# A change to a kernel

A Trainium2 kernel in raw Bass. Each change is traced through the code before it is run; then its result is given, and at the end why.

## The inputs

From the reference program:

~~~python
D_MODEL = 1024
BATCH = 1
SEQ = 512
DEPTH = 1
D_MIX = D_MODEL
ATT_HEADS = 8
ATT_HEAD_DIM = 64
ATT_WIDTH = ATT_HEADS * ATT_HEAD_DIM
DILATED_PATTERNS = ((128, 1), (512, 4), (2048, 16))
Q_BLOCK = 128
ROPE_THETA = 10000.0
GLA_HEADS = 4
GLA_KEY_DIM = 64
GLA_VAL_DIM = 128
GLA_KEY_WIDTH = GLA_HEADS * GLA_KEY_DIM
GLA_VAL_WIDTH = GLA_HEADS * GLA_VAL_DIM
GLA_GATE_RANK = 16
GLA_GATE_NORMALIZER = 16.0
GLA_CHUNK = 64
IN_SPLITS = (ATT_WIDTH, ATT_WIDTH, ATT_WIDTH, GLA_KEY_WIDTH, GLA_KEY_WIDTH,
             GLA_VAL_WIDTH, GLA_VAL_WIDTH, GLA_GATE_RANK)
D_IN = sum(IN_SPLITS)
N_EXPERTS = 32
TOP_K = 4
D_FF = D_MODEL
SWIGLU_LIMIT = 7.0
SWIGLU_ALPHA = 1.702
MOE_BLOCK = 128
NORM_EPS = 1e-6
N_MOD = 6
CHUNK = 64
D_MIX_2 = D_MODEL
D_POOL = D_MIX_2 // 2
POOL_WINDOWS = (2, 4, 8, 16)
N_POOL_GROUPS = len(POOL_WINDOWS)
POOL_GROUP = D_POOL // N_POOL_GROUPS
D_RWKV = D_MIX_2 - D_POOL
RWKV_HEAD = 64
N_RWKV_HEADS = D_RWKV // RWKV_HEAD
DECAY_LORA = 64
def setup_inputs(seed=0):
    out = dict(first_inputs(seed))
    for name, value in second_inputs(seed + 1).items():
        if name != "x":
            out[name + "_2"] = value
    return out
def setup_inputs(seed=0):
    import zlib
    import numpy as np
    out = dict(_drawn_inputs(seed))
    spreads = {}
    factors = {'b_gate_up': 6.79,
     'b_down': 8.0,
     'g_post_ffn': 3.218,
     'pool_scale_2': 3.828,
     'a0_2': 3.377,
     'k_k_2': 7.205,
     'k_a_2': 2.739,
     'gn_gain_2': 3.206,
     'gn_bias_2': 7.855}
    for name, (base, spread) in spreads.items():
        noise = np.random.default_rng([zlib.crc32(name.encode()), seed]).standard_normal(out[name].shape)
        drawn = base * np.exp(spread * noise) if base else spread * noise
        out[name] = __import__('jax').numpy.asarray(drawn.astype(out[name].dtype))
    for name, factor in factors.items():
        out[name] = (out[name] * factor).astype(out[name].dtype)
    return out
~~~

## The kernel

This version passes the check below. Parts that the changes do not touch are left out, as marked.

~~~python
from contextlib import ExitStack
import numpy as np
import concourse.bass as bass
from concourse import mybir
F32 = mybir.dt.float32
F32R = mybir.dt.float32r
I32 = mybir.dt.int32
U32 = mybir.dt.uint32
ALU = mybir.AluOpType
ACT = mybir.ActivationFunctionType
AX = mybir.AxisListType
P = 128
S = 512
NT = S // P
D = 1024
KT = D // P
HA, DA = 8, 64
# ... lines 18 to 22 left out
NE, TOPK = 32, 4
SLOTS = 32
QUARTERS = 4
EXTRA = (S * TOPK) // (SLOTS + 1)
NBLK = NE + EXTRA
PLACES = -(-S // SLOTS)
CODES = NE * PLACES
LINE = 32
ENDS = 2 * P
TABLE = ENDS + NE + LINE
# ... lines 33 to 38 left out
PART = CHUNK // QUARTERS
# ... lines 40 to 97 left out
def count_constant():
    codes, inside = np.arange(CODES), np.arange(P) % SLOTS
    edges = np.arange(PLACES) * SLOTS
    m = np.concatenate([codes, inside, edges]).astype(np.float32)
    return np.ascontiguousarray(np.broadcast_to(m, (P, len(m))))
def token_constant():
    token = np.arange(S, dtype=np.float32).reshape(NT, P).T
    half = (np.arange(P) // SLOTS).astype(np.float32)
    return np.ascontiguousarray(np.concatenate([token, half[:, None]], 1))
def quarter_constant():
    i = np.arange(P)
    return np.ascontiguousarray((i[:, None] // SLOTS == i[None, :] // SLOTS).astype(np.float32))
# ... lines 110 to 115 left out
        self.sem, self.n = sem, 0
    def on(self, eng, open_still=0):
# ... lines 118 to 126 left out
        self.sb = lambda n, s, dt=F32, at=None: (at or ctx).enter_context(nc.sbuf_tensor(n, s, dt))
        self.sem = lambda n: ctx.enter_context(nc.semaphore(n))
# ... lines 129 to 137 left out
        def sem(name):
            own.append(self.nc.alloc_semaphore(name))
            return own[-1]
# ... lines 141 to 146 left out
def persistent(k):
    k.x = k.sb("x", [P, NT, D])
# ... lines 149 to 153 left out
def routing(k, scope):
# ... lines 155 to 161 left out
    k.table = k.sb("table", [1, TABLE], I32, at=scope)
# ... lines 163 to 166 left out
def stage_front(k, front):
    nc, d = k.nc, k.d
    k.gate2 = k.sb("gate2", [P, D], at=front)
    k.mod = k.sb("mod", [P, 4, D], at=front)
# ... lines 171 to 180 left out
    HEAD = D // WB
    ROWS = 4 * D // WB
# ... lines 183 to 187 left out
    with ExitStack() as ctx:
        sb = lambda n, s, dt=F32: k.sb(n, s, dt, at=ctx)
        sem = k.stage_semaphores(ctx)
# ... lines 191 to 195 left out
        gain = sb("gain", [P, D])
        table = sb("rope_table", [P, NT, 2, 2, DA // 2])
# ... lines 198 to 205 left out
        normed = lambda t: k.proj[:, t, D:2 * D]
        turned = lambda q: k.proj[:, q // 2, D_IN - D + q % 2 * S:D_IN - D + (q % 2 + 1) * S]
# ... lines 208 to 300 left out
        with nc.Block() as block:
            @block.sync
            def _(sp):
                sp.dma_start(col[:], d["cols_1"]).then_inc(col_in, 16)
                sp.dma_start(k.x[:], d["x"].rearrange("(t p) n -> p t n", p=P)).then_inc(x_in, 16)
                for n, (kind, j, part) in enumerate(items):
                    if (kind, j) == ("in", 3):
                        sp.dma_start(table[:], d["rope"]).then_inc(rope_in, 16)
# ... lines 309 to 331 left out
            def _(act):
                act.dma_start(k.sq[:], d["square"][:, 0:NSQ, :]).then_inc(sq_in, 16)
                act.wait_ge(mod_zero, 1)
                act.dma_start(flat(k.mod[0:1]), d["b_mod"][:, 2 * D:]).then_inc(bias_in, 16)
# ... lines 336 to 343 left out
                act.activation(rstd[:], sumsq[:], ACT.Sqrt, scale=1.0 / D,
# ... lines 345 to 418 left out
                for t in range(NT):
                    for half in range(2):
                        act.wait_ge(x_turned, 2 * t + half + 1)
                        out = k.proj[:, 2 * half:2 * half + 2, D_IN - D:].rearrange("p a (b s) -> p a b s", b=2)
# ... lines 423 to 452 left out
            def _(pe):
# ... lines 454 to 482 left out
                def project(j, qs=range(KT)):
# ... lines 484 to 486 left out
                    for t in range(NT):
# ... lines 488 to 490 left out
                        for q in qs:
                            if j == 0 and t == 0:
                                pe.wait_ge(hT_ready, q + 1)
                            for a, b in ((0, hi), (0, lo), (1, hi)):
                                mm = pe.matmul(k.bank(4 + t)[:, 0:w], hT[:, a, q, tt], b[:, q, :],
                                               start=(q == 0 and a == 0 and b is hi),
# ... lines 497 to 607 left out
            def _(dve):
# ... lines 609 to 617 left out
                def products(n, a, first):
                    kind, j, part = items[n]
                    arrived(dve, n)
                    for q in range(KT // 2):
                        w = rows_of(n, q)
                        c = silu_c[:, KT // 2 * part + q:KT // 2 * part + q + 1]
                        for side in range(2):
                            at = slice(side * WB // 2, (side + 1) * WB // 2)
                            if part == 0 and q == 0 and first is None:
# ... lines 627 to 633 left out
                    dve.sem_inc(products_done, 1)
                def scale_products(half):
                    for part in range(2):
                        products(items.index(("scale", half, part)), acc[:, half, :], None)
                    dve.sem_inc(scale_ready, 1)
                def row_products(b):
# ... lines 640 to 646 left out
                    dve.sem_inc(row_ready, 1)
# ... lines 648 to 682 left out
                def rotate(t):
                    dve.wait_ge(proj_done, 3 * NT + t + 1)
                    x = k.proj[:, t, 0:2 * S].rearrange("p (h two n) -> p h two n", two=2, n=DA // 2)
                    cs = [table[:, t, :, c, :].unsqueeze(2).broadcast_to([P, 2, HA, DA // 2]) for c in range(2)]
# ... lines 687 to 694 left out
                    dve.sem_inc(rope_done, 1)
# ... lines 696 to 738 left out
def mixers(k, front):
# ... lines 740 to 757 left out
    k.w_out = k.sb("w_out", [P, KT, D], at=front)
    k.w_out_in = k.sem("w_out_in")
    with ExitStack() as ctx:
        sb = lambda n, s, dt=F32: k.sb(n, s, dt, at=ctx)
        sem = k.stage_semaphores(ctx)
# ... lines 763 to 810 left out
        with nc.Block() as block:
            @block.sync
            def _(sp):
# ... lines 814 to 816 left out
                sp.dma_start(d["expert_rows"].rearrange("(b p) n -> p b n", p=SLOTS)[:, NE:, :],
                             zeros[0:SLOTS, :].unsqueeze(1).broadcast_to([SLOTS, EXTRA, D])).then_inc(zeros_out, 16)
# ... lines 819 to 1025 left out
def stage_router(k, front):
    nc, d = k.nc, k.d
    with ExitStack() as ctx:
        sb = lambda n, s, dt=F32: k.sb(n, s, dt, at=ctx)
        sem = k.stage_semaphores(ctx)
        turned = k.catT
        h2 = sb("h2", [P, NT, D])
        scaled = sb("scaled", [P, D])
        junk = sb("router_junk", [P, D])
# ... lines 1035 to 1051 left out
        units = sb("units", [P, NE, PLACES])
# ... lines 1053 to 1068 left out
        y_read = sem("y_read")
# ... lines 1070 to 1083 left out
        with nc.Block() as block:
# ... lines 1085 to 1100 left out
            def _(pe):
# ... lines 1102 to 1110 left out
                def project(t, half):
                    if t >= 2 and half == 0:
                        pe.wait_ge(y_read, t - 1)
# ... lines 1114 to 1177 left out
                pe.wait_ge(y_read, NT)
# ... lines 1179 to 1196 left out
            def _(act):
                def root(part, t):
                    chain(act.activation(rstd[:, part, t:t + 1], sumsq[:, part, t:t + 1], ACT.Sqrt,
                                         scale=1.0 / D, bias=k.eps[:, 0:1]))
# ... lines 1201 to 1206 left out
                def y_norm(t):
# ... lines 1208 to 1211 left out
                    act.sem_inc(y_sumsq, 1)
                def x_norm(t):
# ... lines 1214 to 1217 left out
                    act.sem_inc(x_sumsq, 1)
# ... lines 1219 to 1236 left out
            def _(dve):
                chain = k.dve_chain.on(dve)
                over_c = lambda ap: ap.unsqueeze(1).broadcast_to([P, TOPK, NE])
                def residual(t):
# ... lines 1241 to 1244 left out
                    dve.sem_inc(y_read, 1)
# ... lines 1246 to 1264 left out
                def find_slots(t):
# ... lines 1266 to 1269 left out
                    chain(dve.tensor_tensor(past[:, :, 1:], ranked[:, t, :].unsqueeze(2).broadcast_to(
                        [P, TOPK, PLACES - 1]), edges[:, 1:].unsqueeze(1).broadcast_to(
                        [P, TOPK, PLACES - 1]), ALU.is_ge))
                    chain(dve.tensor_reduce(k.place[:, t, :], past[:, :, 1:], AX.X, ALU.add))
                    dve.scalar_tensor_tensor(k.inside[:, t, :], k.place[:, t, :], -float(SLOTS), ranked[:, t, :],
                                             ALU.mult, ALU.add)
                    chain(dve.scalar_tensor_tensor(code[:, t, :], indexf[:, t, 0:TOPK], float(PLACES),
                                                   k.place[:, t, :], ALU.mult, ALU.add))
                    if t >= 2:
                        dve.wait_ge(slots_ps, t - 1)
                    for c in range(TOPK):
                        dve.tensor_scalar(at_slot[:, t % 2, c, :], insides, k.inside[:, t, c:c + 1], None,
                                          ALU.is_equal)
                        ins = dve.tensor_scalar(at_code[t % 2][:, c, :], codes, code[:, t, c:c + 1],
                                                token[:, t:t + 1], ALU.is_equal, ALU.mult)
                    ins.then_inc(onehots_ready, 1)
                dve.wait_ge(o_root, 1)
                chain(dve.reciprocal(k.o_sums[:], k.o_sums[:]))
                for t in range(NT):
                    o = k.cat[:, t, :].rearrange("p (h n) -> p h n", h=HG)
                    scale = k.o_sums[:, t * HG:(t + 1) * HG].unsqueeze(2).broadcast_to([P, HG, DV])
                    dve.tensor_tensor(o, o, scale, ALU.mult).then_inc(cat_ready, 1)
                dve.wait_ge(x_in, 16)
                residual(0)
                make_h2(0)
                residual(1)
                make_h2(1)
                residual(2)
                make_h2(2)
                dve.wait_ge(const_in, 64)
                choose(0)
                residual(3)
                choose(1)
                make_h2(3)
                find_slots(0)
                choose(2)
                find_slots(1)
                choose(3)
                find_slots(2)
                find_slots(3)
                dve.memset(ones[:], 1.0)
                dve.wait_ge(total_ps, 1)
                total = total_bank[:, 0:NE]
                chain(dve.tensor_tensor(units[:], total.unsqueeze(2).broadcast_to([P, NE, PLACES]),
                                        edges.unsqueeze(1).broadcast_to([P, NE, PLACES]), ALU.is_gt))
                chain(dve.tensor_reduce(cnt[:, 0, :], units[:], AX.X, ALU.add))
                chain(dve.tensor_scalar(cnt[:, 0, :], cnt[:, 0, :], 1.0, None, ALU.max))
                chain(dve.tensor_tensor_scan(cnt[:, 1, :], ones[:], cnt[:, 0, :], 0.0, ALU.mult, ALU.add))
                dve.tensor_tensor(k.base[:], cnt[:, 1, :], cnt[:, 0, :], ALU.subtract)
                chain(dve.tensor_tensor(cmp[:, 0, :], cnt[:, 1, :], token[:, 0:1].broadcast_to([P, NE]),
                                        ALU.is_le))
                dve.tensor_reduce(col[:, 0:1], cmp[:, 0, :], AX.X, ALU.add)
                chain(dve.tensor_tensor(cmp[:, 1, :], cmp[:, 0, :], cnt[:, 0, :], ALU.mult))
                chain(dve.tensor_reduce(col[:, 2:3], cmp[:, 1, :], AX.X, ALU.add))
                dve.tensor_scalar(col[:, 0:1], col[:, 0:1], float(NE - 1), None, ALU.min)
                chain(dve.tensor_tensor(col[:, 3:4], token[:, 0:1], col[:, 2:3], ALU.subtract))
                dve.tensor_scalar(unit_lane[:], insides, col[:, 0:1], None, ALU.is_equal)
                chain(dve.tensor_scalar(col[:, 3:4], col[:, 3:4], float(PLACES - 1), None, ALU.min))
                dve.scalar_tensor_tensor(col[:, 1:2], col[:, 0:1], float(PLACES), col[:, 3:4], ALU.mult, ALU.add
                                         ).then_inc(plan_ready, 1)
                dve.tensor_scalar(k.table[:, ENDS:ENDS + NE], cnt[0:1, 1, :], -1.0, None, ALU.add)
                dve.tensor_copy(k.table[:, TABLE - 1:TABLE], cnt[0:1, 1, NE - 1:NE])
                dve.tensor_scalar(k.table[:, TABLE - 2:TABLE - 1], cnt[0:1, 1, NE - 1:NE], -1.0, None, ALU.add)
                dve.wait_ge(slots_ps, NT)
                dve.tensor_scalar(k.slots[:], k.bank(2)[:, 0:CODES], float(QUARTERS), token[:, NT:NT + 1], ALU.mult,
                                  ALU.add)
                dve.wait_ge(plan_ps, 1)
                dve.tensor_copy(k.lane[:], k.bank(5)[:, 2 * P:3 * P])
                dve.tensor_copy(k.table[:, 0:2 * P], k.bank(5)[0:1, 0:2 * P])
BY_DVE = (0, 1, 3, 4, 6, 8, 9, 11)
BY_ACT = (2, 5, 7, 10)
BLOCKS = STAGED // 2
def stage_experts(k):
    nc, d = k.nc, k.d
    with ExitStack() as ctx:
        sb = lambda n, s, dt=F32: k.sb(n, s, dt, at=ctx)
        sem = k.stage_semaphores(ctx)
        staging = sb("staging", [P, STAGED * CHUNK])
        ring = sb("ring", [P, RING, CHUNK - PART])
        bias = sb("bias", [P, 2, PART], F32R)
# ... lines 1350 to 1355 stand in the diff
        glu = sb("glu", [P, GLU])
        hT = sb("hiddenT", [P, 2, P])
        y = sb("y_rows", [P, D // QUARTERS])
        gsum = sb("gsum", [P, LINE])
        raw_bias = ring[:, RING - 1, 0:PART]
        hidden = glu
        raw_in = k.raw_in
        bias_in = sem("bias_in")
        bias_set = sem("bias_set")
        bias_high = sem("bias_high")
        bias_ready = sem("bias_ready")
        quarter_in = sem("quarter_in")
        pick_ready = sem("pick_ready")
        pick_used = sem("pick_used")
# ... lines 1370 to 1375 stand in the diff
        dve_filled = sem("dve_filled")
        act_filled = sem("act_filled")
        chunk_done = sem("chunk_done")
        lin_ready = sem("lin_ready")
        glu_ready = sem("glu_ready")
        hidden_ready = sem("hidden_ready")
# ... lines 1382 to 1390 stand in the diff
        def units_on(eng):
            return eng.value_load(k.table[0:1, TABLE - 1:TABLE], min_val=NE, max_val=NBLK)
        def expert_on(eng, i):
            return eng.value_load(k.table[0:1, bass.ds(i, 1)], min_val=0, max_val=NE - 1)
        def after(eng, sem, n):
            if not isinstance(n, int) or n > 0:
                eng.wait_ge(sem, n)
        def staged(i, e, c, first, size):
            if isinstance(i, int) and i == 0 and c < EARLY:
                return k.early_slab(c)[:, first:first + size]
            at = (e * (CHUNKS // 2) + c // 2) % BLOCKS
            if isinstance(at, int):
                at = (2 * at + c % 2) * CHUNK + first
                return staging[:, at:at + size]
            return staging[:, bass.ds(at * (2 * CHUNK) + (c % 2 * CHUNK + first), size)]
        def own_slot(m):
            return staging[:, m * CHUNK:(m + 1) * CHUNK]
        def filled(eng, i, pos):
            if pos in BY_ACT:
                eng.wait_ge(act_filled, i * len(BY_ACT) + (BY_ACT.index(pos) + 1))
            else:
                eng.wait_ge(dve_filled, i * len(BY_DVE) + (BY_DVE.index(pos) + 1))
        def store_of(n):
            return d["expert_rows"][bass.ds(n, SLOTS), :].rearrange("r (c n) -> c r n", c=QUARTERS)
        with nc.Block() as block:
            @block.sync
            def _(sp):
                up = lambda e, q: d["w_gate_up"][(e * KT + q) * P:(e * KT + q + 1) * P, :]
                down = lambda e, m: d["w_down"][(e * 4 + m) * P:(e * 4 + m + 1) * P, :]
                def free(c, last):
                    if c < KT:
                        sp.wait_ge(chunk_done, last * CHUNKS + (c + 1))
                    else:
                        sp.wait_ge(chunk_done, last * CHUNKS + (CHUNKS + c + 1))
                def arrived(m):
                    sp.wait_ge(raw_in[m % STAGED], 16 * (m // STAGED + 1))
                    sp.sem_inc(chunk_in, 1)
                for c in range(QUARTERS):
                    sp.dma_start(raw_bias[c * NE:(c + 1) * NE, :], d["b_gate_up"][:, c * PART:(c + 1) * PART]
                                 ).then_inc(bias_in, 16)
                sp.dma_start(quarter[:], d["quarters"]).then_inc(quarter_in, 16)
                for m in range(EARLY - AHEAD):
                    arrived(m)
                for m in range(EARLY, NE * CHUNKS):
                    e, c = m // CHUNKS, m % CHUNKS
                    old = m - STAGED
                    if old >= 0:
                        if old % CHUNKS == 0 or old == 0:
                            of = old // CHUNKS
                            last = sp.value_load(k.table[0:1, ENDS + of:ENDS + of + 1], min_val=0, max_val=NBLK - 1)
                        free(old % CHUNKS, last)
                    sp.dma_start(staging[:, m % STAGED * CHUNK:(m % STAGED + 1) * CHUNK],
                                 up(e, c) if c < KT else down(e, c - KT)).then_inc(raw_in[m % STAGED], 16)
# ... lines 1444 to 1486 stand in the diff
                    mm.then_inc(rows_ps, 1)
                def add_bias(i):
                    pe.wait_ge(pick_ready, i + 1)
                    first = not (isinstance(i, int) and i == 0)
                    if first:
                        pe.wait_ge(lin_ready, i)
                        pe.wait_ge(glu_ready, i)
                    for part in range(2):
                        mm = pe.matmul(k.bank(0), pick[:], bias[:, part, :], start=first and part == 0,
                                       stop=not first and part == 1, skip_group_check=True)
                    mm.then_inc(pick_used, 1)
                def up(i, e, qs=range(KT)):
                    first = isinstance(i, int) and i == 0
                    for q in qs:
                        if q == 0:
                            pe.wait_ge(rowsT_ready, i + 1)
                        filled(pe, i, q)
                        row = slice(q // 2 * SLOTS, (q // 2 + 1) * SLOTS)
                        for c in range(QUARTERS):
                            w = ring[:, q % RING, (c - 1) * PART:c * PART] if c else staged(i, e, q, 0, PART)
                            mm = pe.matmul(k.bank(0)[c * SLOTS:(c + 1) * SLOTS, :], rowsT[:, q % 2, row], w,
                                           start=first and q == 0, stop=not first and q == KT - 1,
                                           skip_group_check=True)
                        mm.then_inc(chunk_done, 1)
                def turn_hidden(i):
                    pe.wait_ge(hidden_ready, i + 1)
                    after(pe, hT_ready, i)
                    for b in range(2):
                        mm = pe.transpose(k.bank(2)[:, b * P:(b + 1) * P], hidden[:, b * P:(b + 1) * P], ident)
                    mm.then_inc(turned_ps, 1)
                def down(n, i, e):
                    for m in range(4):
                        if m == 0:
                            pe.wait_ge(hT_ready, n + 1)
                            after(pe, y_read, n)
                        filled(pe, i, KT + m)
                        for b in range(2):
                            for c in range(QUARTERS):
                                w = (ring[:, (KT + m) % RING, (c - 1) * PART + b * GLU:(c - 1) * PART + (b + 1) * GLU] if c
                                     else staged(i, e, KT + m, b * GLU, GLU))
                                mm = pe.matmul(k.bank(4)[c * SLOTS:(c + 1) * SLOTS, 0:GLU],
                                               hT[:, b, m * SLOTS:(m + 1) * SLOTS], w,
                                               start=(m == 0 and b == 0), stop=(m == 3 and b == 1))
                        mm.then_inc(chunk_done, 1)
                turn_rows(0, y)
                up(0, 0, range(0, KT // 2))
                turn_rows(1)
                up(0, 0, range(KT // 2, KT))
                pe.wait_ge(bias_ready, 1)
                add_bias(0)
                pe.wait_ge(chunk_done, KT)
                pe.sem_inc(chunk_done, CHUNKS - KT)
                pe.wait_ge(settled, EARLY)
                turn_hidden(0)
                turn_rows(2)
                add_bias(1)
                with pe.Fori(1, units) as i:
                    up(i, expert_on(pe, i))
                    down(i - 1, i, expert_on(pe, i - 1))
                    turn_hidden(i)
                    turn_rows(i + 2)
                    add_bias(i + 1)
                end = pe.value_load(k.table[0:1, TABLE - 2:TABLE - 1], min_val=NE - 1, max_val=NBLK - 1)
                pe.wait_ge(chunk_done, units * CHUNKS)
                pe.sem_inc(chunk_done, KT)
                down(end, units, NE - 1)
            @block.scalar
            def _(act):
                units = units_on(act)
                def fill(i, e, pos):
                    act.wait_ge(chunk_in, e * CHUNKS + (pos + 1))
                    after(act, chunk_done, i * CHUNKS + (pos - RING + 1))
                    act.activation(ring[:, pos % RING, :], staged(i, e, pos, PART, CHUNK - PART), ACT.Copy
                                   ).then_inc(act_filled, 1)
                def gate(i):
                    act.wait_ge(lin_ready, i + 1)
                    after(act, turned_ps, i)
                    act.activation(glu[:], k.bank(0)[:, 0:GLU], ACT.Silu, scale=ALPHA).then_inc(glu_ready, 1)
                def hidden_turned(i):
                    act.wait_ge(turned_ps, i + 1)
                    act.wait_ge(chunk_done, i * CHUNKS + CHUNKS)
                    act.activation(hT[:].rearrange("p b n -> p (b n)"), k.bank(2)[:, 0:2 * P], ACT.Copy,
                                   scale=1.0 / ALPHA).then_inc(hT_ready, 1)
                def rows_turned(i, done):
                    act.wait_ge(rows_ps, i + 1)
                    after(act, chunk_done, done)
                    act.activation(rowsT[:].rearrange("p b n -> p (b n)"), k.bank(6)[:, 0:2 * P], ACT.Copy
# ... lines 1574 to 1582 stand in the diff
                act.activation(bias[:, 0, :], raw_bias, ACT.Copy).then_inc(bias_high, 1)
                fill(0, 0, 5)
                for m in (1, 3, 5):
                    act.wait_ge(chunk_done, m + 1)
                    act.activation(own_slot(m), k.early_slab(m), ACT.Copy).then_inc(settled, 1)
                fill(0, 0, 7)
                act.wait_ge(act_filled, 3)
                act.sem_inc(act_filled, 1)
                gate(0)
                rows_turned(1, KT)
                act.wait_ge(settled, EARLY)
                fill(1, expert_on(act, 1), 2)
                hidden_turned(0)
                with act.Fori(1, units) as i:
                    e = expert_on(act, i)
                    fill(i, e, 5)
                    fill(i, e, 7)
                    fill(i, expert_on(act, i - 1), 10)
                    gate(i)
# ... lines 1602 to 1607 stand in the diff
                fill(units, NE - 1, 10)
                act.wait_ge(gate_diff, 1)
# ... lines 1610 to 1615 stand in the diff
                units = units_on(dve)
                def fill(i, e, pos):
                    dve.wait_ge(chunk_in, e * CHUNKS + (pos + 1))
                    after(dve, chunk_done, i * CHUNKS + (pos - RING + 1))
                    dve.tensor_copy(ring[:, pos % RING, :], staged(i, e, pos, PART, CHUNK - PART)).then_inc(dve_filled, 1)
                def linear(i):
                    dve.wait_ge(chunk_done, i * CHUNKS + KT)
                    if isinstance(i, int):
                        dve.wait_ge(pick_used, 1)
                    else:
                        dve.wait_ge(hidden_ready, i)
                    dve.tensor_scalar(lin[:], k.bank(0)[:, GLU:PART], LIMIT + 1.0, 1.0 - LIMIT,
                                      ALU.min, ALU.max).then_inc(lin_ready, 1)
                def finish_hidden(i):
                    dve.wait_ge(glu_ready, i + 1)
                    dve.wait_ge(lin_ready, i + 1)
                    dve.scalar_tensor_tensor(hidden[:], glu[:], GLU_MAX, lin[:], ALU.min, ALU.mult
                                             ).then_inc(hidden_ready, 1)
                def pick_expert(i):
                    after(dve, pick_used, i)
                    dve.tensor_scalar(pick[:], quarter[:], k.lane[:, bass.ds(i, 1)], None, ALU.mult
                                      ).then_inc(pick_ready, 1)
                fill(0, 0, 0)
                fill(0, 0, 1)
                dve.wait_ge(bias_in, 64)
                dve.tensor_scalar(raw_bias[:, GLU:], raw_bias[:, GLU:], 1.0, None, ALU.add).then_inc(bias_set, 1)
                dve.wait_ge(quarter_in, 16)
                pick_expert(0)
                dve.wait_ge(bias_high, 1)
                dve.tensor_tensor(bias[:, 1, :], raw_bias, bias[:, 0, :].bitcast(F32), ALU.subtract
                                  ).then_inc(bias_ready, 1)
                dve.wait_ge(bias_ready, 1)
                fill(0, 0, 3)
                fill(0, 0, 4)
                for m in (0, 2, 4):
                    dve.wait_ge(chunk_done, m + 1)
                    dve.tensor_copy(own_slot(m), k.early_slab(m)).then_inc(settled, 1)
                fill(0, 0, 6)
                pick_expert(1)
                dve.wait_ge(dve_filled, 5)
                dve.sem_inc(dve_filled, 3)
                linear(0)
                finish_hidden(0)
                e = expert_on(dve, 1)
                dve.wait_ge(settled, EARLY)
                fill(1, e, 0)
                fill(1, e, 1)
                with dve.Fori(1, units) as i:
                    e = expert_on(dve, i)
                    fill(i, e, 3)
                    fill(i, e, 4)
                    pick_expert(i + 1)
                    fill(i, e, 6)
                    e_before = expert_on(dve, i - 1)
                    fill(i, e_before, 8)
                    fill(i, e_before, 9)
                    linear(i)
                    fill(i, e_before, 11)
                    finish_hidden(i)
                    e_next = expert_on(dve, i + 1)
                    fill(i + 1, e_next, 0)
                    fill(i + 1, e_next, 1)
                dve.wait_ge(dve_filled, units * len(BY_DVE) + 2)
                dve.sem_inc(dve_filled, 3)
                for pos in (8, 9, 11):
                    fill(units, NE - 1, pos)
                dve.tensor_tensor(k.gates[:], k.top[:, :, 0:TOPK], k.top[:, :, 0:1].broadcast_to([P, NT, TOPK]),
                                  ALU.subtract).then_inc(gate_diff, 1)
                choices = NT * TOPK
                onehot = k.onehot[:].rearrange("p t c e -> p (t c) e")
                spare = (NE - 1) * CHUNKS - 1
                scratch = staging[:, spare % STAGED * CHUNK:spare % STAGED * CHUNK + choices * NE]
                starts = scratch.rearrange("p (a e) -> p a e", e=NE)
                first = gsum[:, 0:choices]
                dve.wait_ge(chunk_done, units * CHUNKS)
                chain(dve.tensor_tensor(starts, onehot, k.base[:].unsqueeze(1).broadcast_to([P, choices, NE]),
                                        ALU.mult))
                chain(dve.tensor_reduce(first, starts, AX.X, ALU.add))
                chain(dve.tensor_tensor(first, first, flat(k.place[:]), ALU.add))
                chain(dve.scalar_tensor_tensor(flat(k.dest[:]), first, float(SLOTS), flat(k.inside[:]), ALU.mult,
# ... lines 1696 to 1720 left out
def stage_second(k):
# ... lines 1722 to 1741 left out
    at = lambda f, size: spent[:, f * (S + 1):f * (S + 1) + size]
    choices = [mixer[:, 2 * t:2 * t + 2].rearrange("p a (b n) -> p (a b) n", b=2) for t in range(NT - 1)]
    choices.append(at(K_F - 4, TOPK * D).rearrange("p (c n) -> p c n", c=TOPK))
    b_down = at(V_F, D)[0:3 * NE, :]
    gate_split = at(G_A, NT * 3 * NE).rearrange("p (t m e) -> p t m e", t=NT, m=3)
    diag = at(V_F + 3, 2 * NT * P).rearrange("p (m n) -> p m n", n=P)
    with ExitStack() as ctx:
        sb = lambda n, s, dt=F32: k.sb(n, s, dt, at=ctx)
        sem = k.stage_semaphores(ctx)
# ... lines 1751 to 1824 left out
        with nc.Block() as block:
# ... lines 1826 to 1850 left out
            def _(pe):
                def low_rank(i, j, rows):
                    pe.matmul(side_bank(i), w_lora[rows, j * P:(j + 1) * P], z2[rows, LR_F, 1:S + 1],
# ... lines 1854 to 1941 left out
            def _(act):
                chain = k.act_chain.on(act)
                def acc_norm(t):
# ... lines 1945 to 1947 left out
                    act.activation(acc_rstd[:, t:t + 1], acc_sumsq[:, t:t + 1], ACT.Sqrt, scale=1.0 / D,
                                   bias=k.eps[:, 0:1]).then_inc(acc_root, 1)
                def x_norm(t):
# ... lines 1951 to 1953 left out
                    act.activation(rstd[:, t:t + 1], sumsq[:, t:t + 1], ACT.Sqrt, scale=1.0 / D,
# ... lines 1955 to 1966 left out
                def sigmoid(out, i, c, done):
                    act.wait_ge(side_ps, i + 1)
                    act.activation(out, side_bank(i), ACT.Sigmoid, bias=k.cols[:, c:c + 1]).then_inc(done, 1)
# ... lines 1970 to 2039 left out
            def _(pool):
                chain = k.pool_chain.on(pool)
                for t in range(NT):
                    for c in range(TOPK):
                        pool.indirect_dma_start(
                            out=choices[t][:, c, :], out_offset=None, in_=d["expert_rows"],
                            in_offset=bass.IndirectOffsetOnAxis(ap=k.dest[:, t, c:c + 1], axis=0)
# ... lines 2047 to 2214 left out
def stage_rwkv(k):
# ... lines 2216 to 2219 left out
    with ExitStack() as ctx:
        sb = lambda n, s, dt=F32: k.sb(n, s, dt, at=ctx)
        sem = k.stage_semaphores(ctx)
# ... lines 2223 to 2228 left out
        w_first = sb("w_out_2_first", [P, 4, D])
# ... lines 2230 to 2237 left out
        at = lambda f: spent[:, f * (S + 1):f * (S + 1) + 4 * S]
# ... lines 2239 to 2248 left out
        gain = spare[:, 0:D]
        normed = spare[:, D:2 * D].rearrange("p (a n) -> p a n", a=2)
        final = product[:].rearrange("p (a t) h n -> p a (t h n)", a=2)
        yb = k.beta
        junk = k.alpha[:].rearrange("p c j n -> p (c j n)")[:, 0:D]
# ... lines 2254 to 2256 left out
        kappa_of = lambda rows, j, c: k.kappa[rows, j, chunk(c)]
        rho_of = lambda rows, j, c: k.rho[rows, j, chunk(c)]
        beta_of = lambda rows, j, c: k.beta[rows, j, chunk(c)]
        alpha_of = lambda rows, j, c: k.alpha[rows, c, j, :]
# ... lines 2261 to 2303 left out
        y_read = sem("rwkv_y_read")
# ... lines 2305 to 2320 left out
        with nc.Block() as block:
# ... lines 2322 to 2334 left out
            def _(pe):
# ... lines 2336 to 2364 left out
                def gather(t):
                    for m in range(4):
                        for half in range(2):
                            for side in range(2):
                                mm = pe.matmul(k.bank(2 * t + half)[halves[side], (4 + m) * CH:(5 + m) * CH],
                                               solveT[halves[half], t, m, side, :],
                                               p[halves[half], t, side, m, :], start=True, stop=True)
                    mm.then_inc(x_ps, 1)
                def by_chunk(out, left, right, t):
                    for h in range(HR):
                        for rows in halves:
                            mm = pe.matmul(out[rows, h * CH:(h + 1) * CH], left[rows, t, h, :], right(rows, t, h),
# ... lines 2377 to 2384 left out
                for t in range(NT):
# ... lines 2386 to 2403 left out
                    spread(2, product[:, 2 * (t % 2)],
                           lambda rows, m, half: heads(k.v_tok[:, t, :])[rows, head(m, half), :])
                    alpha_by_half(t)
                    pe.wait_ge(dve_read, 4 * t + 3)
                    by_chunk(k.bank(6), product[:, 2 * (t % 2) + 1:2 * (t % 2) + 2],
                             lambda rows, _, h: k.v_tok[rows, t, h * CH:(h + 1) * CH], 0).then_inc(prod_ps, 1)
# ... lines 2410 to 2416 left out
                for s in range(NL):
                    for t in range(NT):
# ... lines 2419 to 2421 left out
                        spread(t, level[:, t], lambda rows, m, half: solve[rows, t, m, half, :]).then_inc(p_ps, 1)
                    for t in range(NT):
                        pe.wait_ge(p_ready, NT * s + t + 1)
                        if s < NL - 1:
                            gather(t)
                        else:
                            for m in range(4):
                                for side in range(2):
                                    at = (2 * m + side) * CH
                                    for rows in halves:
                                        mm = pe.matmul(k.bank(2 * t)[rows, at:at + CH], p[rows, t, side, m, :],
                                                       solveT[rows, t, m, side, :], start=True, stop=True)
# ... lines 2434 to 2448 left out
                for t in range(NT):
                    pe.wait_ge(solved_low, t + 1)
                    pe.wait_ge(solved_high, t + 1)
                    for h in range(HR):
                        for rows in halves:
                            mm = pe.matmul(pairs(k.pp[t][rows, h * P:(h + 1) * P]), out_sa[rows, t, h, :],
                                           solved[rows, t, :, h, :], start=True, stop=True)
# ... lines 2456 to 2470 left out
                def outer(c, left, right, start, stop):
                    rows = halves[c % 2]
                    for h in range(HR):
                        mm = pe.matmul(k.bank(4 + c % 2)[halves[h % 2], h // 2 * CH:(h // 2 + 1) * CH],
                                       left[rows, c // 2, h * CH:(h + 1) * CH], right(rows, h),
# ... lines 2476 to 2478 left out
                def with_v(c):
                    outer(c, kappa_tok, lambda rows, h: k.v_tok[rows, c // 2, h * CH:(h + 1) * CH], True, False)
                def first_half(g, units):
                    t, n = g // 2, g % 2
                    for q in units:
# ... lines 2484 to 2491 left out
                for c in range(NCH):
# ... lines 2493 to 2497 left out
                    if c:
                        pe.wait_ge(y_read, c)
# ... lines 2500 to 2509 left out
                    outer(c, beta_tok, lambda rows, h: sa[rows, h * CH:(h + 1) * CH], False, True
# ... lines 2511 to 2532 left out
                pe.wait_ge(y_read, NCH)
# ... lines 2534 to 2537 left out
            def _(act):
# ... lines 2539 to 2584 left out
                for t in range(NT):
                    act.wait_ge(sum_ready, t + 1)
                    chain(act.activation(junk, k.x[:, t, :], ACT.Square, accum_out=sumsq[:, t:t + 1]))
                    act.activation(rstd[:, t:t + 1], sumsq[:, t:t + 1], ACT.Sqrt, scale=1.0 / D,
                                   bias=k.eps[:, 0:1]).then_inc(final_root, 1)
            @block.vector
            def _(dve):
# ... lines 2592 to 2647 left out
                def centre(t):
                    yt = heads(y_v[:, t, :])
                    dve.wait_ge(y_read, 2 * t + 2)
# ... lines 2651 to 2674 left out
                for c in range(NCH):
                    t, rows = c // 2, halves[c % 2]
                    dve.wait_ge(sa_ps, c + 1)
                    dve.tensor_tensor(by_parity(heads(sa[rows, :])), two_banks(0)[rows],
                                      by_parity(solved[rows, t, 0]), ALU.add).then_inc(sa_ready, 1)
# ... lines 2680 to 2685 left out
                    y = by_parity(heads(y_v[rows, t, :]))
                    dve.tensor_tensor(y, y, two_banks(1)[rows], ALU.add).then_inc(y_read, 1)
# ... lines 2688 to 2711 left out
def build(nc, dram):
    with ExitStack() as ctx:
# ... lines 2714 to 2724 left out
        k.gate2 = k.sb("gate2_back", [P, D])
# ... lines 2726 to 2731 left out
def packed_first_columns(a):
    parts = [a["c"], np.asarray(a["b_mod"]).reshape(-1)[0:2 * D], a["g_pre_mix"]]
    return np.ascontiguousarray(np.concatenate([np.asarray(v).reshape(-1, P) for v in parts]).T)
def kernel(**inputs):
# ... lines 2736 to 2738 left out
    arrays = {
# ... lines 2740 to 2742 left out
        "w_gate_up": a["w_gate_up"][0].reshape(NE, KT, P, QUARTERS, GLU, 2).transpose(
            0, 1, 2, 3, 5, 4).reshape(NE * KT * P, CHUNK),
        "w_down": a["w_down"][0].reshape(NE, 4, 2, P, QUARTERS, GLU).transpose(0, 1, 3, 4, 2, 5).reshape(
            NE * 4 * P, CHUNK),
        "b_gate_up": a["b_gate_up"][0].reshape(NE, QUARTERS, GLU, 2).transpose(0, 1, 3, 2).reshape(NE, QUARTERS * PART),
# ... lines 2748 to 2769 left out
    dram["out"] = nc.dram_tensor("out", [S, D], F32, kind="ExternalOutput").ap()
    dram["h2"] = nc.dram_tensor("h2_rows", [S, D], F32, kind="Internal").ap()
    dram["expert_rows"] = nc.dram_tensor("expert_rows", [NBLK * SLOTS, D], F32, kind="Internal").ap()
    dram["gate2"] = nc.dram_tensor("gate2_row", [1, D], F32, kind="Internal").ap()
    build(nc, dram)
    result = run_bass_kernel_spmd(nc, [sent], core_ids=[0])
    return result.results[0]["out"].reshape(1, S, D)
~~~

## The check

Each version is built for the chip and then run in the instruction-level simulator with its race detector on. The run must end, and the outputs must be finite and agree with the reference within bounds. A version can fail by a data race, a semaphore race, a deadlock, NaN or inf, wrong values, a read of memory that it has not written, or a refusal by the build. The simulator fills memory that was never written with NaN and refuses most reads of bytes that still belong to an earlier tile.

## Change 1, to the kernel above

~~~diff
--- before.py
+++ after.py
@@ -1350,6 +1350,7 @@
         quarter = sb("quarter", [P, P])
         pick = sb("pick", [P, P], F32R)
         slot = sb("slot", [P, LINE], I32)
+        landing = sb("rows_landing", [P, D // QUARTERS])
         rows = sb("rows", [P, D // QUARTERS])
         rowsT = sb("rowsT", [P, 2, P])
         lin = sb("lin", [P, GLU])
@@ -1370,6 +1371,10 @@
         slot_ready = sem("slot_ready")
         slot_seen = sem("slot_seen")
         rows_in = sem("rows_in")
+        first_in = [sem(f"first_rows{m}_in") for m in range(2)]
+        rows_here = sem("rows_here")
+        rows_free = sem("rows_free")
+        rows_moved = sem("rows_moved")
         rows_ps = sem("rows_ps")
         rowsT_ready = sem("rowsT_ready")
         chunk_in = sem("chunk_in")
@@ -1382,9 +1387,8 @@
         turned_ps = sem("hidden_turned_ps")
         hT_ready = sem("hiddenT_ready")
         y_read = sem("expert_y_read")
+        y_seen = sem("expert_y_seen")
         y_out = sem("expert_y_out")
-        y_free = sem("expert_y_free")
-        last_out = sem("expert_last_out")
         settled = sem("early_settled")
         gate_diff = sem("gate_diff")
         gate_exp = sem("gate_exp")
@@ -1444,43 +1448,43 @@
                     arrived(m - AHEAD)
                 for m in range(NE * CHUNKS - AHEAD, NE * CHUNKS):
                     arrived(m)
-                end = sp.value_load(k.table[0:1, TABLE - 2:TABLE - 1], min_val=NE - 1, max_val=NBLK - 1)
-                sp.wait_ge(y_read, end + 1)
-                sp.dma_start(store_of(end * SLOTS), y[:]).then_inc(last_out, 16)
-                sp.wait_ge(last_out, 16)
             @block.gpsimd
             def _(pool):
                 units = units_on(pool)
                 by_quarter = d["h2"].rearrange("t (c n) -> (t c) n", c=QUARTERS)
-                def gather(i, out=rows, at=0):
+                def gather(i, out, at, done):
                     code = pool.value_load(k.table[0:1, bass.ds(i + P, 1)], min_val=0, max_val=CODES - 1)
-                    if out is rows:
-                        after(pool, rows_in, 16 * i)
-                        after(pool, rows_ps, i)
                     pool.tensor_copy(slot[:, at:at + 1], k.slots[:, bass.ds(code, 1)]).then_inc(slot_ready, 1)
                     pool.wait_ge(slot_ready, i + 1)
                     pool.sem_inc(slot_seen, 1)
                     pool.indirect_dma_start(
                         out=out[:], out_offset=None, in_=by_quarter,
-                        in_offset=bass.IndirectOffsetOnAxis(ap=slot[:, at:at + 1], axis=0)).then_inc(rows_in, 16)
-                def store_rows(n):
-                    pool.wait_ge(y_read, n)
-                    pool.dma_start(store_of(n * SLOTS - SLOTS), y[:]).then_inc(y_out, 16)
-                    pool.wait_ge(y_out, 16 * n)
-                    pool.sem_inc(y_free, 1)
-                gather(0, y, 1)
-                gather(1)
-                gather(2)
+                        in_offset=bass.IndirectOffsetOnAxis(ap=slot[:, at:at + 1], axis=0)).then_inc(done, 16)
+                def move_rows(i):
+                    pool.wait_ge(rows_in, 16 * i - 16)
+                    pool.wait_ge(rows_ps, i)
+                    pool.sem_inc(rows_free, 1)
+                    pool.tensor_copy(rows[:], landing[:]).then_inc(rows_here, 1)
+                    pool.wait_ge(rows_here, i + 1)
+                    pool.sem_inc(rows_moved, 1)
+                gather(0, y, 1, first_in[0])
+                gather(1, rows, 2, first_in[1])
+                gather(2, landing, 0, rows_in)
+                for m in range(2):
+                    pool.wait_ge(first_in[m], 16)
+                    pool.sem_inc(rows_here, 1)
+                move_rows(2)
+                gather(3, landing, 0, rows_in)
                 with pool.Fori(1, units) as i:
-                    gather(i + 2)
-                    store_rows(i)
-                pool.wait_ge(rows_in, 16 * units + 32)
+                    move_rows(i + 2)
+                    gather(i + 3, landing, 0, rows_in)
+                pool.wait_ge(rows_in, 16 * units + 16)
             @block.tensor
             def _(pe):
                 units = units_on(pe)
                 ident = k.sq[:, IDENT, :]
                 def turn_rows(i, src=rows):
-                    pe.wait_ge(rows_in, 16 * i + 16)
+                    pe.wait_ge(rows_here, i + 1)
                     after(pe, rowsT_ready, i)
                     for b in range(2):
                         mm = pe.transpose(k.bank(6)[:, b * P:(b + 1) * P], src[:, b * P:(b + 1) * P], ident)
@@ -1574,9 +1578,13 @@
                                    ).then_inc(rowsT_ready, 1)
                 def read_y(n, done):
                     act.wait_ge(chunk_done, done)
-                    act.wait_ge(y_free, n + 1)
+                    act.wait_ge(y_out, 16 * n + 16)
                     act.activation(y[:], k.bank(4)[:, 0:GLU], ACT.Copy).then_inc(y_read, 1)
-                act.sem_inc(y_free, 1)
+                def store_y(n):
+                    act.wait_ge(y_read, n + 1)
+                    act.sem_inc(y_seen, 1)
+                    act.dma_start(store_of(n * SLOTS), y[:]).then_inc(y_out, 16)
+                act.sem_inc(y_out, 16)
                 rows_turned(0, 0)
                 fill(0, 0, 2)
                 act.wait_ge(bias_set, 1)
@@ -1602,6 +1610,7 @@
                     rows_turned(i + 1, i * CHUNKS + KT)
                     fill(i + 1, expert_on(act, i + 1), 2)
                     read_y(i - 1, i * CHUNKS + CHUNKS)
+                    store_y(i - 1)
                     hidden_turned(i)
                 act.wait_ge(act_filled, units * len(BY_ACT) + 1)
                 act.sem_inc(act_filled, 2)
@@ -1610,6 +1619,9 @@
                 act.activation(k.gates[:], k.gates[:], ACT.Exp).then_inc(gate_exp, 1)
                 end = act.value_load(k.table[0:1, TABLE - 2:TABLE - 1], min_val=NE - 1, max_val=NBLK - 1)
                 read_y(end, units * CHUNKS + CHUNKS)
+                store_y(end)
+                act.wait_ge(y_out, 16 * units + 16)
+                act.sem_inc(y_seen, 1)
             @block.vector
             def _(dve):
                 chain = k.dve_chain.on(dve)
~~~

### Trace

1. Hunks in order.
   - Buffers: adds `landing` [P, D // QUARTERS] = [128, 256] F32, 1 KiB per partition.
   - Semaphores: adds `first_in[0..1]`, `rows_here`, `rows_free`, `rows_moved` and `y_seen`; drops `y_free` and `last_out`.
   - SP: drops the load of `end`, the last store and its wait.
   - Pool: `gather` takes `out, at, done` and loses its two waits; `move_rows` is new; `store_rows` is gone; the loop runs `move_rows(i + 2)` then `gather(i + 3, ...)`.
   - PE: `turn_rows` waits on `rows_here` instead of `rows_in`.
   - ACT: `read_y` waits on `y_out`; `store_y` is new; `act.sem_inc(y_out, 16)` comes first; stores follow in the loop and at the end, with a final wait.

2. Space and semaphores. `landing` costs 1 KiB per partition. The total cannot be formed because many allocations are left out. The semaphore count rises by four net; the Trainium skill gives 256 per core, and the total in use is not printed. Nothing printed shows either limit reached.

3. Pool prologue.
   - `gather(0, y, 1, first_in[0])` copies into `slot[:, 1:2]`, waits `slot_ready` >= 1 and gathers into `y`.
   - `gather(1, rows, 2, first_in[1])` uses column 2 and `slot_ready` >= 2.
   - `gather(2, landing, 0, rows_in)` uses column 0 and `slot_ready` >= 3.
   - Three destinations, three columns and three completion semaphores are in use, so no two DMAs in flight share a count. `slot` has 32 columns.
   - None of these waits depends on PE, so the first gathers always issue.

4. Could the first `rows_here` counts be raised before the data lands? The pool runs `pool.wait_ge(first_in[m], 16)` and then `pool.sem_inc(rows_here, 1)`. Each gather has its own semaphore and the full 16 is awaited. Count 1 means `y` landed and count 2 means both `y` and `rows` landed. PE's `turn_rows(0, y)` waits for 1 and `turn_rows(1)` waits for 2. Closed.

5. `move_rows(2)`.
   - `rows_in` >= 16*2 - 16 = 16: only `gather(2)` has incremented it, so `landing` is whole.
   - `rows_ps` >= 2: the transposes of `turn_rows(0)` and `turn_rows(1)` have finished, so the old `rows` has been read.
   - The copy raises `rows_here` to 3, and the pool waits for 3.
   - Copy operands are both F32 in SBUF with the same shape, legal for GpSimd, and no PSUM is touched.
   - Does `gather(3)` overwrite `landing` while cores still copy? The Trainium skill's GPSIMD page warns that consecutive Pool instructions are not a barrier between cores. Here `pool.wait_ge(rows_here, i + 1)` waits on the copy's completion, so the DMA issues afterwards.
   - Column 0 of `slot` is rewritten by `gather(3)`; its earlier reader, DMA 2, completed at `rows_in` 16. Closed.

6. Loop trips on the pool.
   - i=1: `move_rows(3)` needs `rows_in` 32 (gathers 2 and 3) and `rows_ps` 3 (`turn_rows(2)`, issued by PE before its loop); it sets `rows_here` to 4. `gather(4)` waits `slot_ready` 5; five gathers will have been counted.
   - i=10: `move_rows(12)` needs `rows_in` 176, which is gathers 2 to 12, eleven of them; it needs `rows_ps` 12, from `turn_rows(11)` in PE trip 9. It sets `rows_here` to 13.
   - i=units-1: `move_rows(units+1)` needs `rows_ps` units+1, from `turn_rows(units)` in PE trip units-2, and gives `rows_here` units+2. PE's last `turn_rows(units+1)` waits exactly that.
   - The last gather is units+2. Gathers 2 to units+2 number units+1, so the count is 16*units+16, matching the final `pool.wait_ge(rows_in, 16 * units + 16)`.
   - No cycle: each pool trip needs a PE event of an earlier trip.

7. Does the further gather read outside its tables? NBLK = 32 + 2048 // 33 = 94, so the largest index is 96 + 128 = 224, below ENDS = 256. For lanes at or past the total, `col[:, 0:1]` is clamped to 31 and `col[:, 3:4]` to PLACES - 1 = 15, so the code stays at most 511. `k.slots` is written over all CODES columns by `dve.tensor_scalar(k.slots[:], ...)`. The fetched block only fills `landing`, which is never moved. Closed.

8. ACT and `y`.
   - `act.sem_inc(y_out, 16)` lets `read_y(0)` pass `wait_ge(y_out, 16)`. Is the earlier content of `y`, block 0's rows, already consumed? `read_y(0)` also waits `chunk_done` >= 24 in trip 1, which PE can reach only after `turn_rows(0, y)` and `up(0)` through `rowsT_ready`. Closed.
   - `read_y(0)` gives `y_read` 1. `store_y(0)` waits for 1 and starts the DMA of `y` to rows 0 to 31.
   - Trip 2: `read_y(1)` waits `y_out` 32, met only by the initial 16 plus the full 16 of store 0, because store 1 is issued later on the same engine. One DMA at a time uses the count.
   - Middle, n=9: wait 160 = 16 + 9 stores. Last: `end` = units-1 waits 16*units, then `store_y(end)` brings 16*units+16, matching the final wait.

9. Mixing a `sem_inc` increment and DMA increments on `y_out`. The Trainium skill's DMA page asks for a dedicated semaphore that is 0 at first DMA use; here it holds 16 when the first store starts. Numerically the waits stay multiples of 16, and the HWDGE early jump of 16 - k cannot complete a count, since the remaining k arrive only with data. The increment and all DMA issues are ordered on ACT. This departs from the rule as worded, and whether the check enforces it cannot be settled from the printed lines. It stays a residual risk.

10. Removed waits. The pool no longer touches `y` after `gather(0)`, so dropping `y_free` leaves the overwrite of `y` after each store ordered by `y_out`. SP's last store moves to ACT, whose wait on `16 * units + 16` keeps the block from ending before the last row lands; `stage_second` then gathers `expert_rows`. Issuing from ACT is HWDGE, with no cast or accumulate, so it is allowed. PE's `after(pe, y_read, n)` still guards bank 4, because `read_y` still increments `y_read`.

11. Could the new ACT waits close a cycle? `store_y(i-1)` waits on ACT's own activation, already issued. `read_y(i-1)` waits on `down(i-1)`, which needs `fill(i, ..., 10)` and `hT_ready` i, both issued earlier by ACT, plus DVE fills 8, 9 and 11. DVE's fill 11 follows `linear(i)`, which needs `up(i)` and `hidden_ready` i. None needs an ACT step after the store. `rows_turned(i + 1)` needs `turn_rows(i+1)`, fed by `move_rows(i+1)` one pool trip earlier. Closed.

12. Store addresses: `store_of((i-1) * SLOTS)` spans the same rows as the former `n * SLOTS - SLOTS`, and `end * SLOTS` is unchanged. Blocks are disjoint.

13. Weighing. No certain fault is found. The riskiest new access is the DMA into `landing` behind the pool copy, closed by `pool.wait_ge(rows_here, i + 1)`; next is the overwrite of `y`, closed by `act.wait_ge(y_out, 16 * n + 16)`. What remains is the mixed use of `y_out` and the unseen space total. The forecast is a pass.

Verdict before the run: it passes the check (chance of passing: 80 in 100).

### Result

The version passed the check. It also gave the right result on a Trainium2 chip.

## Why change 1 passed

A near version failed with a semaphore race:

~~~text
SemaphoreRace: Pool (I-6406) waits for semaphore $131 rows_in >= 16, which can be met by Pool (I-6366) (incremented it to 16) and also by Pool (I-6404) (incremented it to 48): on hardware the wait may pass after either.
~~~

From that version to this one (the hunks that bear on the fault; 3 others are left out):

~~~diff
--- before.py
+++ after.py
@@ -1372,5 +1372,7 @@
         slot_seen = sem("slot_seen")
         rows_in = sem("rows_in")
+        first_in = [sem(f"first_rows{m}_in") for m in range(2)]
         rows_here = sem("rows_here")
+        rows_free = sem("rows_free")
         rows_moved = sem("rows_moved")
         rows_ps = sem("rows_ps")
@@ -1450,5 +1453,5 @@
                 units = units_on(pool)
                 by_quarter = d["h2"].rearrange("t (c n) -> (t c) n", c=QUARTERS)
-                def gather(i, out, at):
+                def gather(i, out, at, done):
                     code = pool.value_load(k.table[0:1, bass.ds(i + P, 1)], min_val=0, max_val=CODES - 1)
                     pool.tensor_copy(slot[:, at:at + 1], k.slots[:, bass.ds(code, 1)]).then_inc(slot_ready, 1)
@@ -1457,24 +1460,24 @@
                     pool.indirect_dma_start(
                         out=out[:], out_offset=None, in_=by_quarter,
-                        in_offset=bass.IndirectOffsetOnAxis(ap=slot[:, at:at + 1], axis=0)).then_inc(rows_in, 16)
+                        in_offset=bass.IndirectOffsetOnAxis(ap=slot[:, at:at + 1], axis=0)).then_inc(done, 16)
                 def move_rows(i):
-                    pool.wait_ge(rows_in, 16 * i + 16)
+                    pool.wait_ge(rows_in, 16 * i - 16)
                     pool.wait_ge(rows_ps, i)
+                    pool.sem_inc(rows_free, 1)
                     pool.tensor_copy(rows[:], landing[:]).then_inc(rows_here, 1)
                     pool.wait_ge(rows_here, i + 1)
                     pool.sem_inc(rows_moved, 1)
-                gather(0, y, 1)
-                gather(1, rows, 2)
-                gather(2, landing, 0)
-                pool.wait_ge(rows_in, 16)
-                pool.sem_inc(rows_here, 1)
-                pool.wait_ge(rows_in, 32)
-                pool.sem_inc(rows_here, 1)
+                gather(0, y, 1, first_in[0])
+                gather(1, rows, 2, first_in[1])
+                gather(2, landing, 0, rows_in)
+                for m in range(2):
+                    pool.wait_ge(first_in[m], 16)
+                    pool.sem_inc(rows_here, 1)
                 move_rows(2)
-                gather(3, landing, 0)
+                gather(3, landing, 0, rows_in)
                 with pool.Fori(1, units) as i:
                     move_rows(i + 2)
-                    gather(i + 3, landing, 0)
-                pool.wait_ge(rows_in, 16 * units + 48)
+                    gather(i + 3, landing, 0, rows_in)
+                pool.wait_ge(rows_in, 16 * units + 16)
             @block.tensor
             def _(pe):
~~~

The place most easily broken is the count that tells the pool a gather has landed. Three gathers are in flight at once at the start: into `y`, `rows` and `landing`. In the near version all three incremented `rows_in`, and only after issuing all three did the pool run `pool.wait_ge(rows_in, 16)` and `pool.wait_ge(rows_in, 32)`. The message names a wait for `rows_in >= 16` that can be met by I-6366 or by I-6404, which brought it to 48; these are likely the first and third gathers.

The rule comes from the message, and the Trainium skill's DMA page agrees: two DMAs in flight that share a semaphore can fill each other's count, so a wait for one of them alone needs a semaphore of its own.

Here the first two gathers finish on `first_in[0]` and `first_in[1]`, each awaited at 16, and `rows_in` counts only gathers into `landing`. `move_rows(i)` waits for `16 * i - 16`: gathers 2 to i, which are i-1 in number. The next gather is issued only after `pool.wait_ge(rows_here, i + 1)`, so at most one DMA counts on `rows_in` at a time. That same wait keeps the gather from overwriting `landing` during the copy. On ACT, `act.wait_ge(y_out, 16 * n + 16)` does the like for the stores of `y`.

The trace in hindsight. The forecast was right. Steps 3 and 4 decided it: separate completion semaphores for the three opening gathers, each awaited in full. Steps 5 and 6 then show one gather at a time on `rows_in`, with the final count of units+1 gathers, 16*units+16. The doubt of step 9, that `act.sem_inc(y_out, 16)` precedes the first store on the same semaphore, is settled for the check, which accepted it, and the chip run gave the right result. Step 2's totals rest on left-out allocations; the build accepted them. The trace passed over the added `sem_inc` calls on `rows_free` and `y_seen`, which sit after waits and which no printed line waits for.

To carry over. When a change puts several DMAs in flight before a loop, check that no wait for part of a count shares its semaphore with a later DMA already issued, unless that DMA was issued only after the counted increments had arrived; then recount the loop's targets for only the DMAs left on that semaphore.
